# A change to a kernel

A Trainium2 kernel in raw Bass. Each change is traced through the code before it is run; then its result is given, and at the end why.

## The inputs

From the reference program:

~~~python
D_MODEL = 1024
BATCH = 1
SEQ = 256
DEPTH = 1
N_META = 16
HEAD_DIM = 64
MIX_WIDTH = D_MODEL
W_A = MIX_WIDTH // 2
W_B = MIX_WIDTH - W_A
N_HEADS_A = W_A // HEAD_DIM
N_HEADS_B = W_B // HEAD_DIM
CONV_A_WIDTH = 3
CONV_B_WIDTH = 31
IN_PROJ_WIDTH = 3 * W_A + 2 * W_B
D_FF = ((8 * D_MODEL // 3 + 255) // 256) * 256
RMS_EPS = 1e-6
LN_EPS = 1e-5
DEPTH_2 = 2
BLOCK = 128
EPS = 1e-6
SB_HEADS = 8
SW_HEADS = 8
SW_KV_HEADS = 2
SW_GROUP = SW_HEADS // SW_KV_HEADS
WINDOW = 128
SB_WIDTH = SB_HEADS * HEAD_DIM
SW_Q_WIDTH = SW_HEADS * HEAD_DIM
SW_KV_WIDTH = SW_KV_HEADS * HEAD_DIM
EVEN_SPLITS = [SB_WIDTH, SB_WIDTH, SB_WIDTH, SW_Q_WIDTH, SW_KV_WIDTH, SW_KV_WIDTH]
EVEN_IN_WIDTH = sum(EVEN_SPLITS)
EVEN_OUT_WIDTH = SB_WIDTH + SW_Q_WIDTH
REL_BUCKETS = 32
REL_MAX_DIST = 128
MLA_HEADS = 16
MLA_NOPE_DIM = 64
MLA_ROPE_DIM = 32
MLA_V_DIM = 64
MLA_Q_RANK = 384
MLA_KV_RANK = 256
MLA_DOWN_WIDTH = MLA_Q_RANK + MLA_KV_RANK + MLA_ROPE_DIM
ROPE_THETA = 10000.0
def setup_inputs(seed=0):
    out = dict(first_inputs(seed))
    for name, value in second_inputs(seed + 1).items():
        if name != "x":
            out[name + "_2"] = value
    return out
def setup_inputs(seed=0):
    import zlib
    import numpy as np
    out = dict(_drawn_inputs(seed))
    spreads = {}
    factors = {'conv_b_bias': 2.803,
     'ln_b_bias': 5.278,
     'attn_norm_2': 6.967,
     'ffn_norm_2': 4.388,
     'even_sinks_2': 8.0,
     'mla_q_norm_2': 8.0,
     'mla_kv_norm_2': 8.0,
     'final_norm_2': 2.839}
    for name, (base, spread) in spreads.items():
        noise = np.random.default_rng([zlib.crc32(name.encode()), seed]).standard_normal(out[name].shape)
        drawn = base * np.exp(spread * noise) if base else spread * noise
        out[name] = __import__('jax').numpy.asarray(drawn.astype(out[name].dtype))
    for name, factor in factors.items():
        out[name] = (out[name] * factor).astype(out[name].dtype)
    return out
~~~

## The kernel

This version passes the check below. Parts that the changes do not touch are left out, as marked.

~~~python
from contextlib import ExitStack
import concourse.bass as bass
import concourse.mybir as mybir
import numpy as np
from concourse.alu_op_type import AluOpType as ALU
F32, F32R, I32 = mybir.dt.float32, mybir.dt.float32r, mybir.dt.int32
ACT = mybir.ActivationFunctionType
P = 128
D = 1024
KT = D // P
T = 256
NB = T // P
META = 16
TM = T + META
WA = 512
CT = WA // P
KA, KB = 3, 31
PAD = KB - 1 - META
FF = 2816
FT = FF // P
HD = 64
NH = 8
MH = 16
QR, KVR, RD = 384, 256, 32
UQ = 4 * (HD + RD)
# ... lines 26 to 29 left out
TAPS_PE = 11
# ... lines 31 to 42 left out
N_SLOTS = _n
TILES = {"in": 20, "out": 8, "gu0": 44, "down0": 8, "ein": 19, "eout": 8, "gu1": 44, "down1": 8,
         "mdown": 6, "uq": 12, "ukv": 17, "mo": 8, "gu2": 44, "down2": 8}
EVENTS = {"uq": 3, "ukv": 4}
TILE0, EV0, _t, _e = {}, {}, 0, 0
for _name, _count in STAGES:
# ... lines 49 to 56 stand in the diff
       ("ln_b_bias", 4), ("conv_b_bias", 4), ("conv_a_w", 12), ("mla_q_norm_2", 3),
       ("mla_kv_norm_2", 2)]
VROW, _r = {}, 0
for _name, _count in VEC:
    VROW[_name] = _r
    _r += _count
# ... lines 63 to 68 left out
def constants():
    c = np.zeros((P, C_END), np.float32)
    i = np.arange(P)
    c[:, C_ID:C_ID + P] = i[:, None] == i[None, :]
    c[:, C_TRI:C_TRI + P] = i[:, None] >= i[None, :]
    strict = np.where(i[:, None] < i[None, :], 0.0, NEG)
    c[:, C_MSB:C_MSB + P] = strict
    c[:, C_MSB + P:C_MSB + 2 * P] = strict
    c[:, C_MLA + P:C_MLA + 2 * P] = np.where(i[None, :] <= i[:, None], 0.0, NEG)
    half = RD // 2
# ... lines 79 to 84 stand in the diff
    large = max_exact + (np.log(np.maximum(rel, 1).astype(np.float32) / max_exact)
                         / np.log(WINDOW / max_exact) * (BUCKETS - max_exact)).astype(np.int32)
    bucket = np.where(rel < max_exact, np.maximum(rel, 0), np.minimum(large, BUCKETS - 1))
    c[:BUCKETS, C_OH:C_OH + JJ] = (np.arange(BUCKETS)[:, None] == bucket[None, :]) & valid[None, :]
    c[:NH, C_NM:C_NM + JJ] = np.where(valid, 0.0, NEG)[None, :]
    return c
def build(nc, a, out):
    ctx = ExitStack()
    with ctx:
# ... lines 94 to 104 left out
        HW_ = FT * T
        arh = sb("arh", [P, HW_], F32R)
        arl = sb("arl", [P, HW_], F32R)
# ... lines 108 to 110 left out
        un = sb("un", [P, 6328])
        con = sb("con", [P, C_TRI])
# ... lines 113 to 128 left out
        cwr = sb("cwr", [P, TAPS_PE * CT], F32R)
        bank = [ctx.enter_context(nc.psum_tensor(f"bank{i}", [P, 512], F32)) for i in range(8)]
        cwb = ssq[:, 0:KB * CT]
        cwl = ssq[:, KB * CT:(KB + TAPS_PE) * CT]
# ... lines 133 to 137 left out
        hl = arl[:, :].rearrange("p (k t) -> p k t", t=T)
        xin = un[:, 0:3 * D].rearrange("p (b d) -> p b d", d=D)
        ybuf = un[:, 0:KT * T].rearrange("p (k t) -> p k t", t=T)
        biasw = un[:, 0:NH * T].rearrange("p (h t) -> p h t", t=T)
        tmp = [un[:, 2048 + T * j:2048 + T * (j + 1)] for j in range(4)]
        vstage = un[:, 5304:5304 + P]
        cstage = un[:, 5304 + P:5304 + 2 * P]
        onehot = un[0:BUCKETS, 5560:5560 + JJ]
        negm_w = un[0:NH, 5560 + JJ:5560 + 2 * JJ]
        wtab = sq[0:NH, :, :].rearrange("p a b -> p (a b)")[:, 0:JJ]
        posi = un[:, 5120:5120 + T].bitcast(I32)
        posf, ang, turns = (un[:, 5120 + T * j:5120 + T * (j + 1)] for j in (1, 2, 3))
        QA, KA_, QB, KBD = 0, 4 * T, 8 * T, 12 * T
        MQ, MK, MQR, MKR = 0, 8 * T, 16 * T, 20 * T
        x0hf, x0lf = (w_[:, :, :].rearrange("p k t -> p (k t)") for w_ in (x0h, x0l))
        x1hf, x1lf = (w_[:, :, :].rearrange("p k t -> p (k t)") for w_ in (x1h, x1l))
        va_ = [un[:, TM * j:TM * (j + 1)] for j in range(8)]
        b1 = [un[:, 8 * TM + T * j:8 * TM + T * (j + 1)] for j in range(2)]
        g1, u1, sl, pr = ([un[:, 3072 + T * (2 * q + j):3072 + T * (2 * q + j + 1)] for j in range(2)]
                          for q in range(4))
        A3, A4 = 3 * P, 4 * P
        sph, spl, wph, wpl, wph1, wpl1 = (
            w_[:, c_:c_ + 2 * A4].rearrange("p (a n) -> p a n", a=2)
            for w_, c_ in ((x0hf, 0), (x0lf, 0), (x0hf, 2 * A4), (x0lf, 2 * A4), (x1hf, 0), (x1lf, 0)))
        GP = PAD + TM
        gb = un[:, 3072:3072 + CT * GP].rearrange("p (c t) -> p c t", t=GP)
        U0 = 3072 + CT * GP
        ub = un[:, U0:U0 + CT * TM].rearrange("p (c t) -> p c t", t=TM)
        Z0 = U0 + CT * TM
        zb = un[:, Z0:Z0 + CT * T].rearrange("p (c t) -> p c t", t=T)
        g_hi, g_lo = (w_[:, 4 * T:4 * T + 2 * GP].rearrange("p (a n) -> p a n", a=2) for w_ in (x1hf, x1lf))
        zsq = un[:, 0:CT * T].rearrange("p (c t) -> p c t", t=T)
        sy = un[:, CT * T:2 * CT * T].rearrange("p (c t) -> p c t", t=T)
        cbuf = un[:, 0:5 * T].rearrange("p (c t) -> p c t", t=T)
# ... lines 172 to 177 stand in the diff
        ones = oner[:, :].bitcast(F32)
        def col(name, j):
            return vec[:, VROW[name] + j:VROW[name] + j + 1]
        def ybuf_tok(b):
            return un[:, 2048 + b * D:2048 + (b + 1) * D]
        ld = [sem(f"slot_landed{i}") for i in range(R)]
# ... lines 184 to 187 left out
        def g(name):
            if name not in S:
                S[name] = sem(name)
            return S[name]
# ... lines 192 to 215 left out
        def _(sp):
# ... lines 217 to 252 left out
            for j in range(4):
                load(SLOT0["uq"] + j, dram["mla_w_uq_2"].rearrange("(k p) n -> p k n", p=P)[:, :, j * UQ:(j + 1) * UQ])
# ... lines 255 to 272 left out
        for n_, c_ in SUMS:
            SQ0[n_], SS0[n_] = _a, _b
            _a += c_
            _b += c_ - 1
# ... lines 277 to 280 left out
        def split_views(s, dst):
            r = s % R
            src, w = raw[:, r, :], dst[:, r, :]
            name = [n for n, _ in STAGES if s >= SLOT0[n]][-1]
            j = s - SLOT0[name]
            if name == "uq":
                kq = QR // P
                x = src[:, 0:kq * UQ].rearrange("p (k h c) -> p k h c", k=kq, h=4)
                y = w[:, 0:kq * UQ].rearrange("p (k n) -> p k n", k=kq)
                return [(x[:, :, :, 0:HD], y[:, :, 0:4 * HD].rearrange("p k (h c) -> p k h c", h=4)),
                        (x[:, :, :, HD:HD + RD], y[:, :, 4 * HD:UQ].rearrange("p k (h c) -> p k h c", h=4))]
            if name == "ukv":
                x = src[:, 0:D].rearrange("p (k h c) -> p k h c", k=2, h=4)
                y = w[:, 0:D].rearrange("p (k u h c) -> p k u h c", k=2, u=2, h=4)
                return [(x[:, :, :, HD * u:HD * (u + 1)], y[:, :, u]) for u in range(2)]
            if name == "mdown" and j == 5:
                x = src[:, 0:KT * RD].rearrange("p (k c) -> p k c", k=KT)
                return [(x.unsqueeze(2).broadcast_to([P, KT, 4, RD]),
                         w[:, 0:D].rearrange("p (k h c) -> p k h c", k=KT, h=4))]
            n = DK[j % 3] * P if name.startswith("down") else D
            return [(src[:, 0:n], w[:, 0:n])]
# ... lines 302 to 307 left out
        def value_views(dst, vi, b, slot, par, window):
            half = slice(HD * par, HD * (par + 1))
            if window:
                return dst[:, b, NH + par:NH + 4:2, half], vt[vi % 2][:, 0:2 * HD].rearrange("p (h c) -> p h c", c=HD)
            return (dst[:, b, slot + par:slot + 4:2, half],
                    vt[vi % 2].rearrange("p (h c) -> p h c", c=HD)[:, par:4:2, :])
# ... lines 314 to 322 left out
        def rot_buf(r):
            return [un[:, 4608 + T * (2 * (r % 2) + j):4608 + T * (2 * (r % 2) + j + 1)] for j in range(2)]
# ... lines 325 to 330 left out
        def _(pe):
# ... lines 332 to 357 left out
            def stat_sum(n):
# ... lines 359 to 361 left out
                if n == 0:
                    pe.wait_ge(g("lnt_done"), CT)
# ... lines 364 to 375 left out
            pe.transpose(bank[6][:, 0:N_VROWS], vstage[0:N_VROWS, :], con[0:N_VROWS, C_ID:C_ID + N_VROWS]).then_inc(g("vec_turned"), 1)
            pe.wait_ge(cwb_landed, 16)
            pe.transpose(bank[5][:, 0:KB * CT], cstage[0:KB * CT, :], con[0:KB * CT, C_ID:C_ID + KB * CT]).then_inc(g("vec_turned"), 1)
# ... lines 379 to 381 left out
            for k in range(KT):
                if k >= 4:
                    pe.wait_ge(g("res_copied"), k - 3)
                pe.transpose(bank[k % 4][:, 0:META], xin[0:META, 0, k * P:(k + 1) * P], con[0:META, C_ID:C_ID + META])
                pe.transpose(bank[k % 4][:, META:META + P], xin[:, 1, k * P:(k + 1) * P], ident)
                pe.transpose(bank[k % 4][:, META + P:TM], xin[:, 2, k * P:(k + 1) * P], ident).then_inc(g("x_turned"), 1)
            def in_free(j):
                if j < 8:
                    pe.wait_ge(g("glu_in"), j + 1)
                elif j < 16:
                    pe.wait_ge(g("ch_in"), j - 8 + 1)
                else:
# ... lines 394 to 400 stand in the diff
                if i == 3:
                    pe.wait_ge(g("rB_done"), 1)
                for q in range(TAPS_PE):
                    k = KB - TAPS_PE + q
                    d = (TAPS_PE * i + q) * P
                    x = (g_hi[:, i % 2, k:k + T], g_lo[:, i % 2, k:k + T])
                    ins = mm3(o, (arh[:, d:d + P], arl[:, d:d + P]), x, q == 0, q == TAPS_PE - 1)
# ... lines 408 to 411 left out
            for q, (t0, t1) in enumerate(((0, META), (META, META + P), (META + P, TM))):
                w_ = t1 - t0
                ins = pe.matmul(bank[7][:, t0:t1], ones[0:w_, :], rows[q][0:w_, 0:w_],
# ... lines 415 to 417 left out
            for j in range(2, 20):
                if j >= 4:
                    in_free(j - 4)
                if j >= 16:
                    tile8(j, j % R, j, (x0h, x0l), T, META)
# ... lines 423 to 427 left out
            for p_ in range(2):
                pe.wait_ge(g("z_done") if p_ == 0 else g("zsq_done"), CT)
                if p_ == 1:
                    pe.wait_ge(g("zc_done"), CT)
                for b in range(NB):
                    for i in range(CT):
# ... lines 434 to 539 left out
            def sb_scores(h):
                po, i = HD * (h % 2), h // 2
# ... lines 542 to 599 left out
            def two(c0, p0=0, p1=P):
                return [w_[p0:p1, c0:c0 + T] for w_ in (arh, arl)]
            def win_parts(h):
                po = HD * (h % 2)
# ... lines 604 to 644 left out
            for s in range(4):
                pe.wait_ge(lo_done, s0 + s + 1)
                for u in range(3):
# ... lines 648 to 650 left out
                    for k in range(QR // P):
                        ins = mm3(acc(t0 + n), wt((s0 + s) % R, k * UQ + u * P), (x1h[:, k, :], x1l[:, k, :]), k == 0, k == QR // P - 1)
                    ins.then_inc(prod, 1)
            s0, t0 = SLOT0["ukv"], TILE0["ukv"]
            for s in range(4):
                pe.wait_ge(lo_done, s0 + s + 1)
                for u in range(4):
# ... lines 658 to 660 left out
                    elif u < 2:
# ... lines 662 to 664 left out
                    for k in range(KVR // P):
                        if u < 2:
                            ins = mm3(acc(t0 + n), wt((s0 + s) % R, k * 512 + u * P),
                                      (x1h[:, 3 + k, :], x1l[:, 3 + k, :]), k == 0, k == KVR // P - 1)
                        else:
                            b = u - 2
                            ins = mm3(acc(t0 + n), (x1h[:, 3 + k, b * P:(b + 1) * P], x1l[:, 3 + k, b * P:(b + 1) * P]),
# ... lines 672 to 680 stand in the diff
            pe.wait_ge(g("rp_lo"), 5)
            pe.wait_ge(g("pt_lo"), NH)
            for t in range(-1, MH + 2):
                if t + 1 < MH:
                    sm_scores(t + 1, NH, mla_parts(t + 1))
                if 1 <= t <= MH:
                    turn(t - 1, NH)
                if t >= 2:
                    h = t - 2
                    weighted(2 * NH + h, h, [w_[:, h % 2, :] for w_ in (wph1, wpl1)], h, g("pt_lo"), NH + h + 1, g("sm_pv_done"))
# ... lines 691 to 694 left out
            for n in range(4):
                b, half = n // 2, n % 2
                for q in range(4):
# ... lines 698 to 701 left out
                    ins = pe.transpose(bank[n][:, q * P:(q + 1) * P], ybuf[:, k, b * P:(b + 1) * P], ident)
                ins.then_inc(g("out_turned"), 1)
        @block.gpsimd
        def _(po):
            def power(n):
                po.wait_ge(g("var_done"), n)
                po.tensor_tensor(rstd[:, :], var[:, :], mhalf[:, :], ALU.pow).then_inc(g("rstd_done"), 1)
            po.dma_start(tab[:, :], a["rel_bias_table_2"]).then_inc(misc_landed, 16)
            po.dma_start(onehot, a["shapes"][0:BUCKETS, C_OH:C_OH + JJ]).then_inc(misc_landed, 16)
            po.dma_start(negm_w, a["shapes"][0:NH, C_NM:C_NM + JJ]).then_inc(misc_landed, 16)
            po.dma_start(sinkb[:, :], a["even_sinks_2"].broadcast_to([P, NH])).then_inc(misc_landed, 16)
            po.wait_ge(g("vec_copied"), 3)
            po.dma_start(fbd, wtab.unsqueeze(1).broadcast_to([NH, P, JJ])).then_inc(g("fbd_landed"), 16)
            power(1)
# ... lines 716 to 725 stand in the diff
            def residual(ph):
                for m in range(KT):
                    po.wait_ge(g("yt_done"), 8 * ph + m + 1)
                    po.tensor_tensor(res[:, m, :], res[:, m, :], tmp[m % 4], ALU.add).then_inc(g("res_done"), 1)
            power(3)
            residual(0)
            power(4)
            po.wait_ge(g("lnt_done"), CT)
            po.wait_ge(g("mixl_done"), KT)
            po.dma_start(posi, a["positions_2"].broadcast_to([P, T])).then_inc(g("pos_landed"), 16)
            power(5)
            residual(1)
            po.wait_ge(g("fbd_landed"), 16)
            po.dma_start(biasw, bass.AP(fbd.tensor, P - 1, [[JJ - 1, P], [P * JJ, NH], [1, T]])).then_inc(g("bias_landed"), 16)
            power(6)
            po.wait_ge(g("qk_in"), 13)
            po.wait_ge(g("qk_lo"), 12)
            for kv in range(2):
                for half in range(2):
                    po.dma_start(kbd[HD * half:HD * (half + 1), kv, :], kbf[HD * kv:HD * (kv + 1), :]).then_inc(g("kbd_landed"), 16)
            for n in range(4, 10):
                if n == 4:
                    po.wait_ge(g("v_in"), 6)
                if n == 8:
                    po.wait_ge(g("v_in"), 14)
                power(3 + n)
        @block.scalar
        def _(act):
            act.dma_start(con[:, :], a["shapes"][:, 0:C_TRI]).then_inc(con_landed, 16)
            act.dma_start(xin[0:META, 0, :], a["meta_tokens"]).then_inc(x_landed, 16)
            for name, count in VEC:
                r0 = VROW[name]
                if name == "conv_a_w":
# ... lines 759 to 764 left out
            act.dma_start(tri, a["shapes"][:, C_TRI:C_TRI + P]).then_inc(g("tri_landed"), 16)
            act.dma_start(cstage[0:KB * CT, :], a["conv_b_w"][0].rearrange("k (c p) -> (k c) p", p=P)).then_inc(cwb_landed, 16)
# ... lines 767 to 781 left out
            def factor(n, dst):
                act.wait_ge(g("stat_rows_done"), n + 2)
                act.copy(dst, bank[7][:, 0:T]).then_inc(g("rB_done"), 1)
            def operand(ph, m, name):
                act.wait_ge(g("res_done"), 8 * ph + m + 1)
                if ph == 5:
                    act.activation(ybuf[:, m, :], res[:, m, :], ACT.Copy, scale=col("final_norm_2", m)).then_inc(g("xg_done"), 1)
                else:
                    gn, g0 = PGAIN[ph]
                    act.activation(OPER[ph][0][:, m, 0:T], res[:, m, :], ACT.Copy, scale=col(gn, g0 + m)).then_inc(g("xh_done"), 1)
                square(name, m, res[:, m, :])
            def phase_product(ph, m):
                b = acc_bank(ph, m)
                if ph < 2:
# ... lines 796 to 801 left out
                    act.activation(ybuf[:, m, :], b, ACT.Copy, scale=col(post, m)).then_inc(g("y_done"), 1)
                    if ph == 0 and m == 0:
                        act.wait_ge(g("lnt_done"), CT)
# ... lines 805 to 815 left out
            def down_steps(f):
                ph, s0 = 2 * f + 1, SLOT0[f"down{f}"]
                for m in range(KT):
# ... lines 819 to 821 left out
                    if f == 0 and m in (2, 5):
                        act.wait_ge(g("angle_done"), 1 if m == 2 else 2)
                        dst = sinb if m == 2 else cosb
                        act.activation(dst[:, :], posf, ACT.Sin).then_inc(g("sin_done"), 1)
            def swiglu_steps(f, n):
                s0, e0 = SLOT0[f"gu{f}"], EV0[f"gu{f}"]
                def loop_hi(i, q):
# ... lines 829 to 833 left out
                    act.copy(whi[:, s % R, 0:D], raw[:, s % R, 0:D]).then_inc(hi_done, 1)
# ... lines 835 to 840 left out
                def hidden(i, kk):
                    J = 2 * i + (FT * f + kk)
                    act.wait_ge(g("sw_done"), J + 1)
                    dst = hh[:, 2 * i + kk, :] if isinstance(i, int) else arh[:, bass.ds(i * (2 * T) + kk * T, T)]
                    act.copy(dst, pr[kk]).then_inc(g("hh_done"), 1)
# ... lines 846 to 861 left out
            act.copy(trir[:, :], tri).then_inc(g("mats_done"), 1)
# ... lines 863 to 865 left out
            for k in range(KT):
                act.wait_ge(g("x_turned"), k + 1)
                act.activation(x0h[:, k, :], bank[k % 4][:, 0:TM], ACT.Copy, scale=col("pre_mix_norm", k)).then_inc(g("xt_hi"), 1)
            hi(2)
            act.wait_ge(x_landed, 48)
            for q in range(3):
                n = META if q == 0 else P
                if q > 0:
                    act.wait_ge(g("ssx_done"), q)
                act.activation(un[0:n, 3072:3072 + D], xin[0:n, q, :], ACT.Square, accum_out=st[0:n, 0, q:q + 1]).then_inc(g("ssx_done"), 1)
            hi(3)
            act.wait_ge(g("vec_copied"), 2)
            act.copy(cwr[:, :], cwb[:, (KB - TAPS_PE) * CT:KB * CT]).then_inc(g("cwr_done"), 1)
            act.wait_ge(g("stat_rows_done"), 1)
            act.copy(rB[:, :], bank[7][:, 0:TM]).then_inc(g("rB_done"), 1)
            def glu_hi(i):
# ... lines 882 to 884 left out
                act.copy(g_hi[:, i % 2, :], gb[:, i, :]).then_inc(g("glu_hi"), 1)
            def mix_hi(i):
                act.wait_ge(g("ya_done"), i + 1)
                act.copy(x1h[:, i, :], b1[i % 2]).then_inc(g("mixh_done"), 1)
            for j in range(20):
                if j >= 2:
                    hi(j + 2)
                if j < 8 and j % 2:
                    p_ = j // 2
                    act.wait_ge(g("glu_in"), j + 1)
                    if p_ >= 2:
                        act.wait_ge(g("G_done"), p_ - 1)
                    act.activation(va_[4 + p_ % 2], va_[2 + p_ % 2], ACT.Sigmoid).then_inc(g("sg_done"), 1)
                if j in GLU_STEP:
# ... lines 899 to 904 stand in the diff
            for i in range(CT):
                act.wait_ge(g("lnt_done"), i + 1)
                act.activation(sy[:, i, :], zb[:, i, :], ACT.Silu, bias=col("ln_b_bias", i)).then_inc(g("sy_done"), 1)
                act.wait_ge(g("sy_done"), i + 1)
                act.copy(x1h[:, CT + i, :], sy[:, i, :]).then_inc(g("yb_hi"), 1)
            square_steps(0)
# ... lines 911 to 916 left out
            def values(vi, b, ps, slot, event):
# ... lines 918 to 921 left out
                n = 2 * HD if window else 4 * HD
                act.activation(vt[vi % 2][:, 0:n], ps[:, 0:n], ACT.Copy, scale=rstd[:, b:b + 1]).then_inc(g("v_in"), 1)
# ... lines 924 to 926 left out
                for par in range(2):
                    dst, src = value_views(vh, vi, b, slot, par, window)
                    act.copy(dst, src).then_inc(g("v_hi"), 1)
            def qk_hi(n):
                act.wait_ge(g("qk_in"), n + 1)
                o = qk_offset(n)
                act.copy(arh[:, o:o + T], tmp[n % 4]).then_inc(g("qk_hi"), 1)
# ... lines 934 to 951 left out
            def o_hi(pair):
                act.wait_ge(*pair_ready(pair))
                act.copy(pair_dst(pair)[0], bank[(7, 1)[pair % 2]][:, 0:T]).then_inc(g("o_hi"), 1)
            act.preload_act_table_set("natural_log_exp_and_others")
            for t in range(NH + 4):
# ... lines 957 to 962 left out
                if 0 <= h < NH:
# ... lines 964 to 966 left out
                    act.copy(wph[:, h % 2, P:A4], at[h % 4]).then_inc(g("wph_done"), 1)
                if 1 <= t <= NH:
# ... lines 969 to 972 left out
                    act.copy(sph[:, h % 2, P:A4], at[4 + h % 2]).then_inc(g("sph_done"), 1)
                if t < NH:
# ... lines 975 to 980 left out
                    act.activation(l_, l_, ACT.Exp, scale=-1.0).then_inc(g("l_step"), 1)
                    act.wait_ge(g("l_step"), 3 * t + 2)
                    act.activation(l_, l_, ACT.Ln, bias=1.0).then_inc(g("l_step"), 1)
                if t == 2:
                    act.wait_ge(g("kbd_landed"), 64)
                    act.copy(arh[:, KBD:KBD + 2 * T], un[:, 2560:2560 + 2 * T]).then_inc(g("kb_hi"), 1)
            def softmax_steps(base, heads, part):
                for t in range(heads + 4):
                    if 2 <= t <= heads + 1:
# ... lines 990 to 997 left out
                        act.copy(part[:, n % 2, P:A4], bank[(6, 0)[n % 2]][:, 0:A3]).then_inc(g("pt_hi"), 1)
# ... lines 999 to 1017 left out
            for j in range(6):
                hi(s0 + j + 2)
                if j == 1:
                    factor(SUM_I["x3"], rB[:, 0:T])
                for c in {1: (0, 1), 2: (2,), 3: (3,), 4: (4,)}.get(j, ()):
                    gn, g0, nm, m = latent(c)
                    act.wait_ge(g("c_in"), c + 1)
                    act.activation(x1h[:, c, :], cbuf[:, c, :], ACT.Copy, scale=col(gn, g0)).then_inc(g("ch_done"), 1)
                    square(nm, m, cbuf[:, c, :])
            factor(SUM_I["q"], rBq)
# ... lines 1028 to 1035 stand in the diff
                for u in range(2):
                    n = 2 * s + u
                    act.wait_ge(g("uq_in"), 3 * s + u + 1)
                    act.copy(arh[:, MQ + T * n:MQ + T * (n + 1)], tmp[n % 4]).then_inc(g("qn_hi"), 1)
                rot_hi(s + 1)
            t0 = TILE0["ukv"]
            for s in range(4):
                hi(SLOT0["ukv"] + s + 2)
                for u in range(2):
                    n = 2 * s + u
                    act.wait_ge(g("kn_in"), n + 1)
                    act.copy(arh[:, MK + T * n:MK + T * (n + 1)], tmp[n % 4]).then_inc(g("kn_hi"), 1)
# ... lines 1048 to 1055 left out
            for n in range(4):
                b, half = n // 2, n % 2
                act.wait_ge(g("out_turned"), n + 1)
                act.activation(ybuf_tok(b)[:, 512 * half:512 * (half + 1)], bank[n][:, :], ACT.Copy,
                               scale=rstd[:, b:b + 1]).then_inc(g("final_done"), 1)
        @block.vector
        def _(v):
            own = g("own_step")
            owned = [0]
            def tick():
                owned[0] += 1
                return owned[0]
# ... lines 1068 to 1074 left out
            def add_square(name, m):
# ... lines 1076 to 1079 left out
                if m == 1:
                    if n > 0:
                        v.wait_ge(g("stat_sum_done"), n)
                    v.tensor_tensor(ssq[:, :], sq[:, 0, :], sq[:, 1, :], ALU.add).then_inc(g("ssq_done"), 1)
                else:
                    v.wait_ge(g("ssq_done"), SS0[name] + m - 1)
                    v.tensor_tensor(ssq[:, :], ssq[:, :], sq[:, m % 2, :], ALU.add).then_inc(g("ssq_done"), 1)
            def variance(n):
                v.wait_ge(g("stat_sum_done"), n + 1)
                v.tensor_scalar(var[:, 0:NB], bank[7][:, 0:NB], 1.0 / WIDTH[SUMS[n][0]], RMS_EPS, ALU.mult, ALU.add).then_inc(g("var_done"), 1)
            def diagonal_rows(n):
                v.wait_ge(g("rstd_done"), n + 3)
                v.wait_ge(g("stat_rows_done"), n + 1)
                for b in range(NB):
                    v.tensor_scalar(rows[b], ident, rstd[:, b:b + 1], None, ALU.mult).then_inc(g("rows_done"), 1)
            def operand_lo(ph, m):
                gn, g0 = PGAIN[ph]
                v.wait_ge(g("xh_done"), 8 * min(ph, 4) + m + 1)
                v.scalar_tensor_tensor(OPER[ph][1][:, m, 0:T], res[:, m, :], col(gn, g0 + m),
                                       OPER[ph][0][:, m, 0:T].bitcast(F32), ALU.mult, ALU.subtract).then_inc(g("xl_done"), 1)
# ... lines 1100 to 1103 left out
            def phase_product(ph, m):
# ... lines 1105 to 1108 left out
                v.tensor_tensor(res[:, m, :], res[:, m, :], acc_bank(ph, m), ALU.add).then_inc(g("res_done"), 1)
# ... lines 1110 to 1117 left out
            def post_norm(ph):
# ... lines 1119 to 1122 left out
                def scaled(m):
                    if m >= 4:
                        v.wait_ge(g("res_done"), 8 * ph + m - 3)
                    v.tensor_tensor(tmp[m % 4], ybuf[:, m, :], rB[:, 0:T], ALU.mult).then_inc(g("yt_done"), 1)
# ... lines 1127 to 1132 left out
            def rope_table(which):
                if which == 0:
                    v.wait_ge(g("pos_landed"), 16)
                    v.tensor_copy(posf, posi).then_inc(own, 1)
                    v.wait_ge(own, tick())
                    v.tensor_scalar(ang, posf, con[:, C_FR:C_FR + 1], None, ALU.mult).then_inc(own, 1)
                    v.wait_ge(own, tick())
                else:
                    v.wait_ge(g("sin_done"), 1)
                    v.tensor_scalar(sinb[:, :], sinb[:, :], con[:, C_SG:C_SG + 1], None, ALU.mult).then_inc(own, 1)
                    tick()
                magic = 1.5 * 2.0 ** 23
                v.tensor_scalar(turns, ang, float(1.0 / (2.0 * np.pi)), 0.25 * which, ALU.mult, ALU.add).then_inc(own, 1)
# ... lines 1146 to 1166 left out
            def swiglu_steps(f, n):
                s0, e0, t0 = SLOT0[f"gu{f}"], EV0[f"gu{f}"], TILE0[f"gu{f}"]
                def loop_lo(i, q):
# ... lines 1170 to 1173 left out
                    v.tensor_tensor(wlo[:, s % R, 0:D], raw[:, s % R, 0:D], whi[:, s % R, 0:D].bitcast(F32),
                                    ALU.subtract).then_inc(lo_done, 1)
                def scaled(i, j):
# ... lines 1177 to 1181 left out
                    v.tensor_tensor((g1, u1)[j % 2][kk], bank[(t0 + j) % 4][:, 0:T], rB[:, 0:T],
                                    ALU.mult).then_inc(g("g1_done") if j % 2 == 0 else g("u1_done"), 1)
                def product(i, kk):
# ... lines 1185 to 1189 left out
                    v.tensor_tensor(pr[kk], u1[kk], sl[kk], ALU.mult).then_inc(g("sw_done"), 1)
                def hidden_lo(i, kk):
                    J = 2 * i + (FT * f + kk)
                    v.wait_ge(g("hh_done"), J + 1)
                    if isinstance(i, int):
                        dst, h_ = hl[:, 2 * i + kk, :], hh[:, 2 * i + kk, :]
                    else:
                        dst, h_ = (w_[:, bass.ds(i * (2 * T) + kk * T, T)] for w_ in (arl, arh))
                    v.tensor_tensor(dst, pr[kk], h_.bitcast(F32), ALU.subtract).then_inc(g("hl_done"), 1)
# ... lines 1199 to 1232 left out
            v.tensor_copy(cwb, bank[5][:, 0:KB * CT]).then_inc(g("vec_copied"), 1)
            v.wait_ge(g("vec_turned"), 3)
            v.tensor_tensor(wtab, bank[4][0:NH, 0:JJ], negm_w, ALU.add).then_inc(g("vec_copied"), 1)
# ... lines 1236 to 1238 left out
            for k in range(KT):
                v.wait_ge(g("xt_hi"), k + 1)
                v.scalar_tensor_tensor(x0l[:, k, :], bank[k % 4][:, 0:TM], col("pre_mix_norm", k),
                                       x0h[:, k, :].bitcast(F32), ALU.mult, ALU.subtract).then_inc(g("xt_lo"), 1)
                v.tensor_copy(res[:, k, :], bank[k % 4][:, META:TM]).then_inc(g("res_copied"), 1)
# ... lines 1244 to 1246 left out
            v.tensor_scalar(var[0:META, 0:1], st[0:META, 0, 0:1], 1.0 / D, RMS_EPS, ALU.mult, ALU.add).then_inc(own, 1)
            tick()
            v.tensor_scalar(var[:, 1:3], st[:, 0, 1:3], 1.0 / D, RMS_EPS, ALU.mult, ALU.add).then_inc(g("var_done"), 1)
            v.memset(gb[:, :, 0:PAD], 0.0).then_inc(own, 1)
            tick()
            v.wait_ge(g("cwr_done"), 1)
            v.tensor_tensor(cwl, cwb[:, (KB - TAPS_PE) * CT:KB * CT], cwr[:, :].bitcast(F32), ALU.subtract).then_inc(g("cw_split"), 1)
            v.wait_ge(g("rstd_done"), 1)
            for q in range(3):
                v.tensor_scalar(rows[q], ident, rstd[:, q:q + 1], None, ALU.mult).then_inc(g("rows_done"), 1)
            lo(3)
            def evacuate(j):
# ... lines 1259 to 1263 left out
                if j < 8:
                    if p_ >= 2:
                        v.wait_ge(g("G_done"), p_ - 1)
                    dst, done = va_[2 * q + p_ % 2], g("glu_in")
                elif j < 16:
                    if p_ >= 2:
                        v.wait_ge(g("U_done"), p_ - 1)
                    else:
                        v.wait_ge(g("G_done"), CT)
                    dst, done = va_[2 * q + p_ % 2], g("ch_in")
                else:
                    i = j - 16
                    if i >= 2:
                        v.wait_ge(g("mixl_done"), i - 1)
                    dst, done, factors, n = b1[i % 2], g("b_in"), rB[:, META:TM], T
                v.tensor_tensor(dst, src[:, 0:n], factors, ALU.mult).then_inc(done, 1)
            def glu(i):
                v.wait_ge(g("sg_done"), i + 1)
                v.tensor_tensor(gb[:, i, PAD:GP], va_[i % 2], va_[4 + i % 2], ALU.mult).then_inc(g("G_done"), 1)
# ... lines 1283 to 1300 stand in the diff
                w_ = cwb[:, k * CT + i:k * CT + i + 1]
                x = gb[:, i, k:k + T]
                dst = zb[:, i, :] if k % 2 == 0 else sq[:, i % 2, :]
                if k == 0:
                    v.wait_ge(g("G_done"), i + 1)
                    if i == 0:
                        v.wait_ge(g("fbd_landed"), 16)
                    v.tensor_scalar(dst, x, w_, col("conv_b_bias", i), ALU.mult, ALU.add).then_inc(own, 1)
                elif k == 1:
                    v.tensor_scalar(dst, x, w_, None, ALU.mult).then_inc(own, 1)
                elif k < KV_:
                    v.wait_ge(own, last[k % 2])
                    v.scalar_tensor_tensor(dst, x, w_, dst, ALU.mult, ALU.add).then_inc(own, 1)
                else:
                    v.wait_ge(own, max(last))
                    v.tensor_tensor(zb[:, i, :], zb[:, i, :], sq[:, i % 2, :], ALU.add).then_inc(own, 1)
                last[k % 2] = tick()
            def join_taps(i):
                v.wait_ge(g("taps_done"), i + 1)
                v.wait_ge(own, owned[0])
                v.tensor_tensor(zb[:, i, :], zb[:, i, :], bank[4 + i][:, 0:T], ALU.add).then_inc(g("z_done"), 1)
            def mix_lo(i):
                v.wait_ge(g("mixh_done"), i + 1)
                v.tensor_tensor(x1l[:, i, :], b1[i % 2], x1h[:, i, :].bitcast(F32), ALU.subtract).then_inc(g("mixl_done"), 1)
            work = [(i, k) for i in range(CT) for k in range(KV_ + 1)]
            joined = 0
            for j in range(20):
                if j >= 2:
# ... lines 1329 to 1336 stand in the diff
                if j >= 17:
                    mix_lo(j - 17)
# ... lines 1339 to 1344 stand in the diff
                        if work:
                            tap(*work.pop(0))
                if joined < 3 and j >= 9 + 4 * joined and (not work or work[0][0] > joined):
                    join_taps(joined)
                    joined += 1
            mix_lo(3)
            while work:
                tap(*work.pop(0))
            while joined < CT:
# ... lines 1354 to 1357 left out
            v.tensor_scalar(mean, bank[7][:, 0:NB], 1.0 / WA, None, ALU.mult).then_inc(own, 1)
            v.wait_ge(own, tick())
            v.wait_ge(g("stat_rows_done"), 1)
            for b in range(NB):
                v.tensor_scalar(rows[b], ident, st[:, 0, 3 + b:4 + b], None, ALU.mult).then_inc(g("ln_rows"), 1)
            v.wait_ge(g("ln_bcast"), 1)
            for i in range(CT):
                v.tensor_tensor(zb[:, i, :], zb[:, i, :], bank[7][:, 0:T], ALU.subtract).then_inc(g("zc_done"), 1)
            v.wait_ge(g("ln_sum"), 2)
            v.tensor_scalar(var[:, 0:NB], bank[7][:, 0:NB], 1.0 / WA, LN_EPS, ALU.mult, ALU.add).then_inc(g("var_done"), 1)
            v.wait_ge(g("rstd_done"), 2)
            for b in range(NB):
                v.tensor_scalar(rows[b], ident, rstd[:, b:b + 1], None, ALU.mult).then_inc(g("ln_rows"), 1)
            v.wait_ge(g("ln_bcast"), 2)
            for i in range(CT):
                v.scalar_tensor_tensor(zb[:, i, :], zb[:, i, :], col("ln_b_gain", i), bank[7][:, 0:T],
                                       ALU.mult, ALU.mult).then_inc(g("lnt_done"), 1)
            for i in range(CT):
                v.wait_ge(g("yb_hi"), i + 1)
                v.tensor_tensor(x1l[:, CT + i, :], sy[:, i, :], x1h[:, CT + i, :].bitcast(F32), ALU.subtract).then_inc(g("mixl_done"), 1)
# ... lines 1378 to 1382 left out
            def qk_in(n, t):
# ... lines 1384 to 1386 left out
                dst = kbf if n == 12 else tmp[n % 4]
                scale = HD ** -0.5 if n < 4 or 8 <= n < 12 else 1.0
                v.scalar_tensor_tensor(dst, bank[t % 4][:, 0:T], scale, rB[:, 0:T], ALU.mult, ALU.mult).then_inc(g("qk_in"), 1)
            def qk_lo(n):
                v.wait_ge(g("qk_hi"), n + 1)
                o = qk_offset(n)
                v.tensor_tensor(arl[:, o:o + T], tmp[n % 4], arh[:, o:o + T].bitcast(F32), ALU.subtract).then_inc(g("qk_lo"), 1)
            def v_lo(vi, b, slot):
                v.wait_ge(g("v_hi"), 2 * (vi + 1))
                window = vi in (4, 5)
                for par in range(2):
                    dst, src = value_views(vl, vi, b, slot, par, window)
# ... lines 1399 to 1431 left out
            def o_lo(pair):
                v.wait_ge(g("o_hi"), pair + 1)
                h_, l_ = pair_dst(pair)
                v.tensor_tensor(l_, bank[(7, 1)[pair % 2]][:, 0:T], h_.bitcast(F32), ALU.subtract).then_inc(g("o_lo"), 1)
# ... lines 1436 to 1438 left out
            for t in range(NH + 4):
                if t < NH:
# ... lines 1441 to 1443 left out
                    v.tensor_tensor(at[t % 4], bank[4 + t % 2][:, P:A4], con[:, C_MSB:C_MSB + A3], ALU.add).then_inc(g("zm_done"), 1)
                if 1 <= t <= NH:
                    h = t - 1
                    v.wait_ge(g("l_step"), 3 * h + 3)
                    v.scalar_tensor_tensor(at[4 + h % 2], at[h % 4], 0.0, at[4 + h % 2], ALU.max, ALU.add).then_inc(g("sp_done"), 1)
                if 2 <= t <= NH + 1:
                    h = t - 2
                    v.wait_ge(g("sb_sums_done"), h + 1)
                    v.tensor_tensor(at[h % 4], at[h % 4], bank[(6, 0)[h % 2]][:, P:A4], ALU.subtract).then_inc(g("sb_d"), 1)
                if 3 <= t <= NH + 2:
                    h = t - 3
                    v.wait_ge(g("wph_done"), h + 1)
                    v.tensor_tensor(wpl[:, h % 2, P:A4], at[h % 4], wph[:, h % 2, P:A4].bitcast(F32), ALU.subtract).then_inc(g("w_lo"), 1)
                if 1 <= t <= NH:
                    h = t - 1
                    v.wait_ge(g("sph_done"), h + 1)
                    v.tensor_tensor(spl[:, h % 2, P:A4], at[4 + h % 2], sph[:, h % 2, P:A4].bitcast(F32), ALU.subtract).then_inc(g("sp_lo"), 1)
                if t >= 4 and t % 2:
                    o_lo((t - 4) // 2)
                if t == 2:
                    v.wait_ge(g("kb_hi"), 1)
                    v.tensor_tensor(arl[:, KBD:KBD + 2 * T], un[:, 2560:2560 + 2 * T],
                                    arh[:, KBD:KBD + 2 * T].bitcast(F32), ALU.subtract).then_inc(g("kb_lo"), 1)
            def softmax_steps(base, heads, part, part_lo):
                for t in range(heads + 4):
                    if t < heads:
                        v.wait_ge(g("scores_done"), base + t + 1)
                        s_ = st[:, t % 2, :]
                        for b, c0, c1 in ((0, 0, P), (1, P, A3)):
# ... lines 1473 to 1477 left out
                            v.tensor_tensor_reduce(at[t % 2][:, c0:c1], z, bias, 1.0, first,
                                                   ALU.add, ALU.max, s_[:, b:b + 1]).then_inc(g("t_done"), 1)
                        v.wait_ge(g("t_done"), 2 * (base + t + 1))
                        v.tensor_scalar(s_[:, 2:4], s_[:, 0:2], -1.0, None, ALU.mult).then_inc(g("negm_done"), 1)
                    if 1 <= t <= heads:
# ... lines 1483 to 1486 left out
                        if base == 0:
                            total = s_[:, 8:10]
                            v.tensor_tensor(total, s_[:, 4:6], s_[:, 6:8], ALU.add).then_inc(own, 1)
                            v.wait_ge(own, tick())
                        v.reciprocal(s_[:, 10:12], total).then_inc(own, 1)
                        v.wait_ge(own, tick())
                        for b, c0, c1 in ((0, 0, P), (1, P, A3)):
                            x = at[2 + n % 2][:, c0:c1]
                            v.tensor_scalar(x, x, s_[:, 10 + b:11 + b], None, ALU.mult).then_inc(g("p_done"), 1)
                    if 2 <= t <= heads + 1:
                        n = t - 2
                        v.wait_ge(g("pt_hi"), base + n + 1)
                        v.tensor_tensor(part_lo[:, n % 2, P:A4], bank[(6, 0)[n % 2]][:, 0:A3],
                                        part[:, n % 2, P:A4].bitcast(F32), ALU.subtract).then_inc(g("pt_lo"), 1)
# ... lines 1501 to 1507 left out
            def c_in(c):
                v.wait_ge(prod, ev("mdown", c))
                v.tensor_tensor(cbuf[:, c, :], acc_tile("mdown", c), rB[:, 0:T], ALU.mult).then_inc(g("c_in"), 1)
            def c_lo(c):
                gn, g0, nm, m = latent(c)
                v.wait_ge(g("ch_done"), c + 1)
                v.scalar_tensor_tensor(x1l[:, c, :], cbuf[:, c, :], col(gn, g0), x1h[:, c, :].bitcast(F32),
                                       ALU.mult, ALU.subtract).then_inc(g("cl_done"), 1)
                add_square(nm, m)
            def rotate(r):
                x, y = rot_buf(r)
                v.stream_shuffle(y, x, [(i + RD // 2) % RD for i in range(RD)]).then_inc(own, 1)
                v.wait_ge(own, tick())
                v.tensor_tensor(x, x, cosb[:, :], ALU.mult).then_inc(own, 1)
                tick()
                v.tensor_tensor(y, y, sinb[:, :], ALU.mult).then_inc(own, 1)
                v.wait_ge(own, tick())
# ... lines 1525 to 1532 stand in the diff
                lo(s0 + j + 2)
                if j == 0:
                    variance(n)
                    diagonal_rows(n)
                if j == 1:
                    v.wait_ge(g("rB_done"), n + 2)
# ... lines 1539 to 1541 left out
                elif 2 <= j < 5:
                    c_in(j)
                    c_lo(j - 1)
                elif j == 5:
                    c_lo(4)
                    v.wait_ge(prod, ev("mdown", 5))
                    v.tensor_tensor(rot_buf(0)[0], acc_tile("mdown", 5), rB[:, 0:T], ALU.mult).then_inc(g("kr_in"), 1)
# ... lines 1549 to 1555 left out
            scale = (HD + RD) ** -0.5
            def q_in(s, u):
                n = 3 * s + u
                v.wait_ge(prod, ev("uq", n))
                if u < 2:
                    if s >= 2:
                        v.wait_ge(g("qn_lo"), 2 * s + u - 3)
                    dst = tmp[(2 * s + u) % 4]
                else:
                    if s >= 1:
                        v.wait_ge(g("rp_lo"), s)
                    dst = rot_buf(s + 1)[0]
                v.scalar_tensor_tensor(dst, acc_tile("uq", n), scale, rBq, ALU.mult, ALU.mult).then_inc(g("uq_in"), 1)
            def split_lo(hi_sem, lo_sem, n, o):
                v.wait_ge(hi_sem, n + 1)
                v.tensor_tensor(arl[:, o:o + T], tmp[n % 4], arh[:, o:o + T].bitcast(F32), ALU.subtract).then_inc(lo_sem, 1)
# ... lines 1572 to 1585 left out
            for s in range(4):
                lo(SLOT0["ukv"] + s + 2)
                for u in range(2):
# ... lines 1589 to 1594 left out
                    v.tensor_tensor(tmp[n % 4], acc_tile("ukv", 4 * s + u), rB[:, 0:T], ALU.mult).then_inc(g("kn_in"), 1)
# ... lines 1596 to 1624 left out
~~~

## The check

Each version is built for the chip and then run in the instruction-level simulator with its race detector on. The run must end, and the outputs must be finite and agree with the reference within bounds. A version can fail by a data race, a semaphore race, a deadlock, NaN or inf, wrong values, a read of memory that it has not written, or a refusal by the build. The simulator fills memory that was never written with NaN and refuses most reads of bytes that still belong to an earlier tile. The race detector takes semaphore waits and drains, with what follows from them, as order. Queue order serves between TensorE's matmuls and transposes, except in the row-tile case below; on another engine it does not order a compute instruction's write after an earlier compute instruction's read, whatever the distance. It also counts as data races, when nothing orders them, two engines on one PSUM bank and 32-partition quadrant, reads included; two matmuls from different row tiles of one tiling mode into one bank and quadrant; and two Pool instructions in which different Q7 cores both read or both write the same 16 partitions, the cores being counted from each operand's start partition. A wait on an engine's compute instruction covers its earlier compute instructions. Most reads of SBUF or PSUM bytes last written under another tensor's name are refused, padding included.

## Change 1, to the kernel above

~~~diff
--- before.py
+++ after.py
@@ -49,8 +49,8 @@
     TILE0[_name], EV0[_name] = _t, _e
     _t += TILES[_name]
     _e += _count * EVENTS.get(_name, 1)
-C_ID, C_MSB, C_MLA, C_FR, C_SG, C_TRI, C_OH, C_NM = 0, 128, 384, 640, 641, 642, 770, 1153
-C_END = 1536
+C_ID, C_MSB, C_MLA, C_FR, C_SG, C_PAR, C_TRI, C_OH, C_NM = 0, 128, 384, 640, 641, 642, 644, 772, 1155
+C_END = 1538
 JJ = 2 * T - 129
 VEC = [("pre_mix_norm", 8), ("post_mix_norm", 8), ("pre_ffn_norm", 8), ("post_ffn_norm", 8),
        ("attn_norm_2", 16), ("ffn_norm_2", 16), ("final_norm_2", 8), ("ln_b_gain", 4),
@@ -79,6 +79,7 @@
     freqs = np.power(np.float32(10000.0), -np.arange(half, dtype=np.float32) / np.float32(half))
     c[:, C_FR] = freqs[i % half]
     c[:, C_SG] = np.where(i % RD < half, -1.0, 1.0)
+    c[:, C_PAR], c[:, C_PAR + 1] = (i // RD + 1) % 2, i // RD % 2
     rel = T - 1 - np.arange(JJ)
     valid = (rel >= 0) & (rel < WINDOW)
     max_exact = BUCKETS // 2
@@ -172,6 +173,7 @@
         kbf = un[:, 5760:5760 + T]
         kbd = un[:, 2560:2560 + 2 * T].rearrange("p (a t) -> p a t", a=2)
         vt = [un[:, 3072 + T * j:3072 + T * (j + 1)] for j in range(2)]
+        cterm = un[:, 2688:2688 + T]
         cav = [un[:, 1088 + T * j:1088 + T * (j + 1)] for j in range(4)]
         at = [un[:, 3072 + A3 * j:3072 + A3 * (j + 1)] for j in range(8)]
         ident = con[:, C_ID:C_ID + P]
@@ -394,7 +396,8 @@
                     pe.wait_ge(g("b_in"), j - 16 + 1)
             def taps(i):
                 pe.wait_ge(g("glu_lo"), i + 1)
-                pe.wait_ge(g("diag_done"), 2 * TAPS_PE * (i + 1))
+                pe.wait_ge(g("diag_hi"), TAPS_PE * (i + 1))
+                pe.wait_ge(g("diag_lo"), TAPS_PE * (i + 1))
                 o = bank[4 + i][:, 0:T]
                 if i == 0:
                     pe.wait_ge(g("vec_copied"), 3)
@@ -672,9 +675,9 @@
                                       wt((s0 + s) % R, k * 512 + 4 * HD, 4 * HD), k == 0, k == KVR // P - 1)
                     ins.then_inc(prod, 1)
             def mla_parts(h):
-                po, pr_ = HD * (h % 2), RD * (h % 4)
+                po, pr_ = HD * (h % 2), 2 * RD * (h % 4 // 2)
                 return [(two(MQ + T * (h // 2), po, po + HD), two(MK + T * (h // 2), po, po + HD)),
-                        (two(MQR + T * (h // 4), pr_, pr_ + RD), two(MKR, pr_, pr_ + RD))]
+                        (two(MQR + T * (h // 4), pr_, pr_ + 2 * RD), two(MKR + T * (h % 2), pr_, pr_ + 2 * RD))]
             pe.wait_ge(g("kn_lo"), KT)
             pe.wait_ge(g("qn_lo"), KT)
             pe.wait_ge(g("v_lo"), 16)
@@ -716,10 +719,27 @@
             po.wait_ge(g("cw_split"), 1)
             for i in range(CT):
                 for q in range(TAPS_PE):
-                    d = (TAPS_PE * i + q) * P
-                    c_ = q * CT + i
-                    po.tensor_scalar(arh[:, d:d + P], ident, cwr[:, c_:c_ + 1].bitcast(F32), None, ALU.mult).then_inc(g("diag_done"), 1)
-                    po.tensor_scalar(arl[:, d:d + P], ident, cwl[:, c_:c_ + 1], None, ALU.mult).then_inc(g("diag_done"), 1)
+                    d, c_ = (TAPS_PE * i + q) * P, q * CT + i
+                    po.tensor_scalar(arl[:, d:d + P], ident, cwl[:, c_:c_ + 1], None, ALU.mult).then_inc(g("diag_lo"), 1)
+            for i in range(CT):
+                po.wait_ge(g("ch_in"), 2 * i + 2)
+                po.tensor_tensor(ub[:, i, :], va_[i % 2], va_[2 + i % 2], ALU.mult).then_inc(g("U_done"), 1)
+                po.wait_ge(g("U_done"), i + 1)
+                for k in range(KA):
+                    x = ub[:, i, META - KA + 1 + k:META - KA + 1 + k + T]
+                    dst = cav[i] if k == 0 else cterm
+                    if k == 2:
+                        po.wait_ge(g("cav_done"), KA * i + 2)
+                    elif k == 0 and i > 0:
+                        po.wait_ge(g("cav_done"), KA * i)
+                    ins = po.tensor_scalar(dst, x, col("conv_a_w", k * CT + i), None, ALU.mult)
+                    if k == 0:
+                        ins.then_inc(g("cav_done"), 1)
+                    else:
+                        ins.then_inc(g("cterm_done"), 1)
+                        po.wait_ge(g("cterm_done"), (KA - 1) * i + k)
+                        po.wait_ge(g("cav_done"), KA * i + k)
+                        po.tensor_tensor(cav[i], cav[i], cterm, ALU.add).then_inc(g("cav_done"), 1)
             po.memset(vh[:, :, :, :].bitcast(F32), 0.0).then_inc(g("v_zero"), 1)
             po.memset(vl[:, :, :, :].bitcast(F32), 0.0).then_inc(g("v_zero"), 1)
             power(2)
@@ -899,6 +919,12 @@
                     glu_hi(GLU_STEP[j])
                 if j >= 16:
                     mix_hi(j - 16)
+                if j in (1, 2, 4, 6):
+                    i = (1, 2, 4, 6).index(j)
+                    act.wait_ge(g("cwr_done"), 1)
+                    for q in range(TAPS_PE):
+                        d, c_ = (TAPS_PE * i + q) * P, q * CT + i
+                        act.activation(arh[:, d:d + P], ident, ACT.Copy, scale=cwr[:, c_:c_ + 1].bitcast(F32)).then_inc(g("diag_hi"), 1)
             for i in range(CT):
                 act.wait_ge(g("zc_done"), i + 1)
                 act.activation(zsq[:, i, :], zb[:, i, :], ACT.Square).then_inc(g("zsq_done"), 1)
@@ -1028,8 +1054,14 @@
             factor(SUM_I["kv"], rB[:, 0:T])
             def rot_hi(r):
                 act.wait_ge(g("rot_done"), r + 1)
-                o = MKR if r == 0 else MQR + T * (r - 1)
-                act.copy(arh[:, o:o + T], rot_buf(r)[0]).then_inc(g("rp_hi"), 1)
+                if r == 0:
+                    for par in range(2):
+                        o = MKR + T * par
+                        ins = act.activation(arh[:, o:o + T], rot_buf(0)[0], ACT.Copy, scale=con[:, C_PAR + par:C_PAR + par + 1])
+                else:
+                    o = MQR + T * (r - 1)
+                    ins = act.copy(arh[:, o:o + T], rot_buf(r)[0])
+                ins.then_inc(g("rp_hi"), 1)
             rot_hi(0)
             for s in range(4):
                 hi(SLOT0["uq"] + s + 2)
@@ -1283,18 +1315,6 @@
             def glu_low(i):
                 v.wait_ge(g("glu_hi"), i + 1)
                 v.tensor_tensor(g_lo[:, i % 2, :], gb[:, i, :], g_hi[:, i % 2, :].bitcast(F32), ALU.subtract).then_inc(g("glu_lo"), 1)
-            def short_convolution(i):
-                v.wait_ge(g("ch_in"), 2 * i + 2)
-                v.tensor_tensor(ub[:, i, :], va_[i % 2], va_[2 + i % 2], ALU.mult).then_inc(g("U_done"), 1)
-                v.wait_ge(g("U_done"), i + 1)
-                for k in range(KA):
-                    x = ub[:, i, META - KA + 1 + k:META - KA + 1 + k + T]
-                    w_ = col("conv_a_w", k * CT + i)
-                    if k == 0:
-                        v.tensor_scalar(cav[i], x, w_, None, ALU.mult).then_inc(own, 1)
-                    else:
-                        v.scalar_tensor_tensor(cav[i], x, w_, cav[i], ALU.mult, ALU.add).then_inc(own, 1)
-                    v.wait_ge(own, tick())
             KV_ = KB - TAPS_PE
             last = [0, 0]
             def tap(i, k):
@@ -1329,8 +1349,6 @@
                     lo(j + 2)
                 if j % 2 == 0 and 2 <= j <= 8:
                     glu(j // 2 - 1)
-                if j % 2 == 0 and 10 <= j <= 16:
-                    short_convolution(j // 2 - 5)
                 evacuate(j)
                 if j in GLU_STEP:
                     glu_low(GLU_STEP[j])
@@ -1339,6 +1357,7 @@
                 if j >= 16:
                     i = j - 16
                     v.wait_ge(g("b_in"), i + 1)
+                    v.wait_ge(g("cav_done"), KA * (i + 1))
                     v.tensor_tensor(b1[i % 2], b1[i % 2], cav[i], ALU.mult).then_inc(g("ya_done"), 1)
                 if j >= 4:
                     for _i in range(5):
@@ -1525,8 +1544,15 @@
                 v.tensor_tensor(x, x, y, ALU.add).then_inc(g("rot_done"), 1)
             def rot_lo(r):
                 v.wait_ge(g("rp_hi"), r + 1)
-                o = MKR if r == 0 else MQR + T * (r - 1)
-                v.tensor_tensor(arl[:, o:o + T], rot_buf(r)[0], arh[:, o:o + T].bitcast(F32), ALU.subtract).then_inc(g("rp_lo"), 1)
+                if r == 0:
+                    for par in range(2):
+                        o = MKR + T * par
+                        ins = v.scalar_tensor_tensor(arl[:, o:o + T], rot_buf(0)[0], con[:, C_PAR + par:C_PAR + par + 1],
+                                                     arh[:, o:o + T].bitcast(F32), ALU.mult, ALU.subtract)
+                else:
+                    o = MQR + T * (r - 1)
+                    ins = v.tensor_tensor(arl[:, o:o + T], rot_buf(r)[0], arh[:, o:o + T].bitcast(F32), ALU.subtract)
+                ins.then_inc(g("rp_lo"), 1)
             s0 = SLOT0["mdown"]
             n = SUM_I["x3"]
             for j in range(6):
~~~

### Trace

1. Hunks in order.
- Constants: two `C_PAR` columns at 642 and 643; `C_TRI` 644, `C_OH` 772, `C_NM` 1155, `C_END` 1538; `con` grows by 2 columns.
- `constants()`: parity masks `(i // 32 + 1) % 2` and `i // 32 % 2`.
- New `cterm = un[:, 2688:2944]`.
- PE `taps`: waits on `diag_hi` and `diag_lo` in place of `diag_done`.
- PE `mla_parts`: rope rows become 64 wide at partition 0 or 64; keys from `MKR + T * (h % 2)`.
- Pool: keeps the `arl` diagonals; takes over the short convolution (`ub`, `va_`, `cav`, `cterm`; `ch_in`, `U_done`, `cav_done`, `cterm_done`).
- ACT: writes the `arh` diagonals at j = 1, 2, 4, 6.
- ACT `rot_hi(0)` and DVE `rot_lo(0)`: two masked key copies.
- DVE: `short_convolution` and its call removed; a `cav_done` wait added before the `b1` product.

2. Constants. `JJ` = 512 − 129 = 383; 772 + 383 = 1155; 1155 + 383 = 1538. `con` is loaded as `[:, 0:C_TRI]`, so 642 and 643 arrive with `con_landed`. The offsets agree.

3. Rope keys. `MKR` = 20T = 5120; two copies end at 5632 = `FT * T`, the exact end of `arh`. For h = 1: `pr_` = 0, rows 0..63 of the query hold heads 0 and 1; key copy par = 1 has mask `i // 32 % 2`, zero on rows 0..31, one on 32..63, so head 1 is picked. For h = 6: `pr_` = 64, par = 0 keeps rows 64..95, which is head 6 % 4 = 2. The key rope is replicated four times by the `mdown` broadcast, so values match. `rp_hi` rides on the second ACT write and covers the first; `rp_lo` counts stay at 5. Columns 5376..5632 held `hh[:, 21]` under the same tensor name, read by the `down1` matmuls; `rot_done` follows `kr_in`, which waits on `prod` of `mdown` 5, a later PE instruction. That write is ordered. Row tiles at 0 and 64 already carry the nope part; the banks in `sm_scores` are left out.

4. Diagonals. ACT emits 11 `diag_hi` per i, Pool 11 `diag_lo` per i; `taps(0)` waits for 11 of each, `taps(3)` for 44. One engine feeds each semaphore. ACT reads `cwr`, its own write, behind `act.wait_ge(g("cwr_done"), 1)`. An ACT write into F32R `arh` and a fp32 pointer scale are both forms it can encode; the destinations d = 0..5504+128 are disjoint. `glu_hi(i)` needs `G_done` ≥ i+1, issued by DVE at j = 2i+2, so it stands after the diagonal batch at j = 1, 2, 4, 6 or beside it; nothing in the batch waits on PE. No cycle forms here.

5. Who used the `cterm` bytes before? `xin[:, 2, :]` is 2048..3072, read by PE transposes and the ACT `Square`. Pool waits `ch_in` ≥ 2, from DVE `evacuate(9)`, which comes after DVE waits on `rstd_done` 1 and on PE results. `va_[7]` ends at 2176 and `b1` covers 2176..2688, so `cterm` overlaps neither; `gb` starts at 3072. `tmp[2]`, `tmp[3]` are written in `post_norm`, after DVE has waited `cav_done` 12. These are ordered.

6. Pool convolution, i = 0. k = 0 writes `cav[0]`, `cav_done` = 1. k = 1 writes `cterm`, `cterm_done` = 1, waits 1 and `cav_done` 1, adds, `cav_done` = 2. k = 2 waits `cav_done` 2 before overwriting `cterm`, then `cterm_done` 2, add, `cav_done` = 3. For i = 1, k = 0 waits `cav_done` 3, which covers the last read of `cterm`. For i = 3: waits 9, 10, 11; `cterm_done` 7 and 8; end value 12. DVE waits 3, 6, 9, 12. All operands start at partition 0 in SBUF, so each Q7 core keeps its own 16 partitions. The `cterm` and `cav` chain closes on those waits.

7. Does `cav` overlap something still in use? `cav[i]` = 1088 + 256i: 1088..1344, 1344..1600, 1600..1856, 1856..2112. With TM = 272, `va_[4]` = 1088..1360 and `va_[5]` = 1360..1632, read by `glu`. `ch_in` 2 comes from DVE after `glu(3)` and after `v.wait_ge(g("G_done"), CT)`, so Pool's first `cav` write follows those reads.

8. `va_` reuse. `evacuate(12)` (p_ = 2 on the pair count implied by `ch_in` 2i+2) waits `U_done` 1 before overwriting `va_[0]`; `evacuate(14)` waits 2. `U_done` now comes from Pool's product, which needs only `ch_in` 2 and 4, raised at j = 9 and 11. The definition of `p_` is left out. Reuse is guarded and no deadlock follows: Pool's earlier waits (`cw_split`, `power(1)`) precede the loop.

9. `ub` = U0..Z0 with GP = 14 + 272 = 286, U0 = 3072 + 1144 = 4216, Z0 = 5304. The ACT `Square` scratch 3072..4096 lies below it, and `zb` starts at 5304. `ub` has one writer now, Pool, and `po.wait_ge(g("U_done"), i + 1)` orders its read.

10. Waits lost with the removed block: DVE's waits on `ch_in`, `U_done` and `own` after each tap. Did they order other DVE work? `own` ticks vanish together with their increments, so `tick()` stays in step; `tap` uses `last`, `join_taps` uses `owned[0]`. `evacuate(8)` waits `G_done` 4 itself. For j ≥ 16, `b1[i % 2]` is first written at j = 16; before, DVE had waited on its own step just ahead, yet of the buffers used before then `b1` overlaps only `xin`, read by PE and ACT. The `sq` and `zb` taps of a new i: `tap(2, 1)` writes `sq[:, 0]` after `tap(0, 20)` read it; between them `tap(1, k)` waits `own` on later DVE instructions, which covers it. The `own` waits in `tap` carry that order without the removed lines.

11. Pool neighbours after the loop: the `vh`, `vl` memsets now run after `cav_done` work, later than before; `power(2)` waits `var_done` 2, raised after DVE's loop, which needs `cav_done` 12, and Pool reaches that before `power(2)`. Later writes over `cav` and `va_` (`zsq` 0..1024, `sy` 1024..2048 by ACT) follow `zc_done` and `lnt_done`, issued by DVE after its `cav_done` 12 wait, which covers all Pool reads and writes there. Those overlaps are ordered too.

12. Weighing. Counts agree, the masks select the right head, and each new cross-engine access has a wait. The riskiest is Pool's rewrite of `cterm` after its own add read it, closed by `po.wait_ge(g("cav_done"), KA * i + 2)` and `KA * i`. Next comes the 64-row rope matmul, whose bank use lies in omitted lines. The forecast is a pass.

Verdict before the run: it passes the check (chance of passing: 80 in 100).

### Result

The version failed with a data race.

~~~text
PsumBankConflict: PSUM bank conflict (core 0): PE WRITE(bank5) and the earlier PE WRITE(bank5) both use PSUM bank 5, partitions 0-31, and nothing orders them: the earlier instruction is PE instruction #5329 and engine PE is only synchronized with PE instructions through #5314. PSUM collision: two Tensor Engine matmuls from different row tiles (stationary operands at SBUF partitions 64 and 0, tiling mode 64x128) write the same PSUM bank quadrant (partitions 0-127 and 0-127) without ordering. The PE array runs different row tiles of one tiling mode concurrently; on trn2 this is NRT error 1004 (PSUM_COLLISION) at 4 or more fp32 columns per matmul and silently wrong sums at 1-2 columns.
Prior Instruction I-4866 :  PE Matmult out=[dt.float32@bank5_set:[[512, 128], [1, 256]]] in=[dt.float32r@arh_set+362496:[[5632, 64], [1, 256]], dt.float32r@arl_set+360448:[[5632, 64], [1, 128]]] start_tensor_calc=False stop_tensor_calc=False tile_size=(64, 128) tile_position=(64, 0) 
Current Instruction I-4867 :  PE Matmult out=[dt.float32@bank5_set:[[512, 128], [1, 256]]] in=[dt.float32r@arh_set+5376:[[5632, 64], [1, 256]], dt.float32r@arh_set+4096:[[5632, 64], [1, 128]]] start_tensor_calc=False stop_tensor_calc=False tile_size=(64, 128) tile_position=(0, 0) 
~~~

## Trying a fix

The message names two PE matmuls into bank 5. The prior one, I-4866, reads `arh` at 362496 = 64 * 5632 + 2048, which is `MK` on partition 64, and `arl` at `MQ`. That is the nope part of head 1. The current one, I-4867, reads `arh` at 5376 = `MKR + T` and 4096 = `MQR` from partition 0. That is the rope part of head 1. The changed `pr_ = 2 * RD * (h % 4 // 2)` gives 0 where `po` is 64; h % 4 = 2 gives the reverse. Both parts are now 64 rows, so they are two row tiles of one mode, where queue order does not serve. A repair must place rope on the nope half. Reordering rope columns of `uq` to heads 0, 2, 1, 3 does so and keeps two key copies in the 5632 columns; four 128-row copies would not fit.

~~~diff
--- before.py
+++ after.py
@@ -291,5 +291,7 @@
                 y = w[:, 0:kq * UQ].rearrange("p (k n) -> p k n", k=kq)
                 return [(x[:, :, :, 0:HD], y[:, :, 0:4 * HD].rearrange("p k (h c) -> p k h c", h=4)),
-                        (x[:, :, :, HD:HD + RD], y[:, :, 4 * HD:UQ].rearrange("p k (h c) -> p k h c", h=4))]
+                        *[(x[:, :, par:4:2, HD:HD + RD],
+                           y[:, :, 4 * HD + 2 * RD * par:4 * HD + 2 * RD * (par + 1)].rearrange("p k (h c) -> p k h c", h=2))
+                          for par in range(2)]]
             if name == "ukv":
                 x = src[:, 0:D].rearrange("p (k h c) -> p k h c", k=2, h=4)
@@ -676,7 +678,7 @@
                     ins.then_inc(prod, 1)
             def mla_parts(h):
-                po, pr_ = HD * (h % 2), 2 * RD * (h % 4 // 2)
+                po = HD * (h % 2)
                 return [(two(MQ + T * (h // 2), po, po + HD), two(MK + T * (h // 2), po, po + HD)),
-                        (two(MQR + T * (h // 4), pr_, pr_ + 2 * RD), two(MKR + T * (h % 2), pr_, pr_ + 2 * RD))]
+                        (two(MQR + T * (h // 4), po, po + HD), two(MKR + T * (h % 4 // 2), po, po + HD))]
             pe.wait_ge(g("kn_lo"), KT)
             pe.wait_ge(g("qn_lo"), KT)
~~~

Both parts of every head now start at `po`, so each group stays on one row tile. Head h lands at rope block 2 * (h % 2) + h % 4 // 2, and key copy h % 4 // 2 keeps exactly that block. Rotation and sign repeat every 32 rows, so they are unaffected. The main risk is the third view in `split_views`: its callers are left out, though one and two views already yield one count per slot. Values after the stop are untested. A pass is likely. Chance of passing: 85 in 100.

The patched version passed the check.

In this run the race detector reported nothing and the values agreed; the patched version was not run on a chip. The sentence before the patch that a repair must place rope on the nope half is too strong: a wait on the earlier part's completion before the later part would also order the two writes. The patch cures the fault with no added wait, and it keeps the 64-row rope parts and both masked key copies. That a third view in `split_views` leaves one count per slot was a guess at left-out callers, which this run bears out. No other printed place needs the same mend.

## Why change 1 failed

The rule comes from the message and from the Trainium skill, "PSUM — Partial Sum Buffer", which agree: two TensorE writes from different row tiles of one tiling mode into one bank and quadrant collide, and queue order does not separate them.

In the passing kernel the rope part had 32 rows (`pr_ + RD`), so it was likely in another tiling mode and outside the rule; that pass settles nothing about the chip.

By that page, at 256 columns a chip raises error 1004 where the two writes overlap (not run).

The trace in hindsight. Step 3 went wrong at "Row tiles at 0 and 64 already carry the nope part; the banks in `sm_scores` are left out." It assumed that a start partition already in use is safe for a second matmul, and never set `pr_` beside `po` for one head. Both heads it traced show the mismatch: it wrote `pr_` = 0 for h = 1, where `po` is 64, and `pr_` = 64 for h = 6, where `po` is 0. The printed `mla_parts` returns both parts for a single `sm_scores` call, as two terms of one head's score, so a shared output was the likely case even with that body left out. Step 12 listed the rope matmul second among risks, yet forecast a pass with it open. The mask arithmetic and the bounds of the two key copies in step 3 hold, and the patched version still rests on them.

To carry over. When a change alters the row count or start partition of a matmul operand, list for each index the start partition and row-tile height of every matmul that writes the same PSUM bank and 32-partition quadrant, whether or not the columns are the same. Equal tile heights at different starts, with the same tile width, are different row tiles of one mode. TensorE queue order does not separate them, so they need a wait or an explicit drain between them, different banks or quadrants, a common row tile, or different tiling modes.
